# A change to a kernel

A Trainium2 kernel in raw Bass. Each change is traced through the code before it is run; then its result is given, and at the end why.

## The inputs

From the reference program:

~~~python
D_MODEL = 1024
BATCH = 1
SEQ = 1024
DEPTH = 1
D_LRU = 1024
LRU_HEADS = 16
LRU_BW = D_LRU // LRU_HEADS
RG_C = 8.0
CONV_K = 4
D_SSD = 1024
SSD_HEAD_DIM = 64
SSD_HEADS = D_SSD // SSD_HEAD_DIM
SSD_GROUPS = 4
SSD_STATE = 128
SSD_CHUNK = 128
SSD_CONV_DIM = D_SSD + 2 * SSD_GROUPS * SSD_STATE
D_MIX = D_LRU + D_SSD
IN_COLS = 2 * D_LRU + D_SSD + SSD_CONV_DIM + SSD_HEADS
MOE_GROUPS = 4
EXPERTS_PER_GROUP = 8
N_EXPERTS = MOE_GROUPS * EXPERTS_PER_GROUP
TOP_K = 2
D_EXPERT = 512
MOE_BLOCK = 128
EPS = 1e-6
kernel_name = "hybrid_rglru_ssd_hmoe_trunk"
~~~

The reference program's inputs, by name, type and shape:

~~~text
x: float32 [1, 1024, 1024]
norm_mix: float32 [1, 1024]
w_in: float32 [1, 1024, 5136]
lru_conv_w: float32 [1, 4, 1024]
lru_conv_b: float32 [1, 1024]
lru_wa: float32 [1, 16, 64, 64]
lru_ba: float32 [1, 16, 64]
lru_wx: float32 [1, 16, 64, 64]
lru_bx: float32 [1, 16, 64]
lru_lambda: float32 [1, 1024]
lru_norm: float32 [1, 1024]
ssd_conv_w: float32 [1, 4, 2048]
ssd_conv_b: float32 [1, 2048]
ssd_dt_bias: float32 [1, 16]
ssd_a_log: float32 [1, 16]
ssd_d: float32 [1, 16]
ssd_norm: float32 [1, 1024]
w_out: float32 [1, 2048, 1024]
norm_ffn: float32 [1, 1024]
w_coarse: float32 [1, 1024, 4]
b_coarse: float32 [1, 4]
w_fine: float32 [1, 4, 1024, 8]
b_fine: float32 [1, 4, 8]
w_gate: float32 [1, 32, 1024, 512]
w_up: float32 [1, 32, 1024, 512]
w_down: float32 [1, 32, 512, 1024]
final_norm: float32 [1024]
~~~

## The kernel

This version passes the check below. Parts that the changes do not touch are left out, as marked.

~~~python
from contextlib import ExitStack
import numpy as np
import concourse.bass as bass
from concourse import mybir
F32 = mybir.dt.float32
F32R = mybir.dt.float32r
I32 = mybir.dt.int32
ALU = mybir.AluOpType
ACT = mybir.ActivationFunctionType
AX_X = mybir.AxisListType.X
P = 128
D = 1024
SEQ = 1024
KT = D // P
TT = SEQ // P
# ... lines 16 to 20 left out
NE = MG * EG
DE = 512
# ... lines 23 to 37 left out
MAX_OVER = 15
NBLK = NE + MAX_OVER
NS_BLK = NE - 1
CH = KT + DE // P
KD = DE // P
HL = 6
GU_AT, DN_AT = KT - CH, KT
FINAL_AT = NS_BLK * CH + GU_AT
# ... lines 46 to 48 left out
for _n, _s in PV_SIZES.items():
    PV[_n] = sum(PV_SIZES[m] for m in list(PV_SIZES)[:list(PV_SIZES).index(_n)])
# ... lines 51 to 54 left out
    def link(self, ins):
        ins.then_inc(self.sem, 1)
        self.done += 1
        self.eng.wait_ge(self.sem, self.done if self.turn is None else self.turn + self.done)
# ... lines 59 to 63 left out
def link(eng, ins, sem, value):
    ins.then_inc(sem, 1)
    eng.wait_ge(sem, value)
# ... lines 67 to 69 left out
def overflow_blocks(eng, n_over, body):
    def some(lo, hi):
        with eng.Fori(lo, hi) as o:
            with eng.If(n_over > o):
                body(o)
    some(0, 3)
    with eng.If(n_over > 3):
        some(3, MAX_OVER)
def build(nc, a):
    with ExitStack() as ctx:
        def sb(name, shape, dt=F32):
            return ctx.enter_context(nc.sbuf_tensor(name, shape, dt))
        def sem(name):
            return ctx.enter_context(nc.semaphore(name))
        def dram(name, shape):
            return nc.dram_tensor(name, shape, F32).ap()
        acs_d, ea_d = dram("acs_d", [TT, NH, P]), dram("ea_d", [TT, NH, P])
        z_d, hr_d = dram("z_d", [KT, P, SEQ]), dram("hr_d", [KT, P, SEQ])
        h2_d, y_d = dram("h2_d", [SEQ, D]), dram("y_d", [2 * SEQ, D])
        x2_d, wts_d = dram("x2_d", [SEQ, D]), dram("wts_d", [2 * SEQ, 1])
        ps = ctx.enter_context(nc.psum_tensor("ps", [P, 8, 512], F32))
        def pair(b):
            return ps[:, b:b + 2, :].rearrange("p b n -> p (b n)")
        pv = sb("pv", [P, NPV])
        ident = sb("ident", [P, P])
        ones = sb("ones", [P, P])
        prep = sb("prep", [P, 4, 8])
        eps = sb("eps", [P, 2])
        stat = sb("stat", [P, 8, 16])
        cst = sb("cst", [P, 128 + 16 + 8 + 128])
        tri = sb("tri", [P, P])
        tab_i = sb("tab_i", [P, 2, NBLK], I32)
# ... lines 102 to 108 stand in the diff
        mixer = ExitStack()
        def hold(stack, name, shape, dt=F32):
            return stack.enter_context(nc.sbuf_tensor(name, shape, dt))
        XBX = hold(mixer, "XBX", [P, KT, SEQ])
        XBB = hold(mixer, "XBB", [P, KT, SEQ])
        XH = hold(mixer, "XH", [P, KT, SEQ], F32R)
        XL = hold(mixer, "XL", [P, KT, SEQ], F32R)
        T = hold(mixer, "T", [P, 8 * D])
        raw = hold(mixer, "raw", [P, RAW, GR])
        GH = hold(mixer, "GH", [P, SPL, GR], F32R)
        GL = hold(mixer, "GL", [P, SPL, GR], F32R)
        M = hold(mixer, "M", [P, 6912])
        mixer.close()
        def area_of(tile):
            def area(at, *dims):
                n = int(np.prod(dims))
                assert at + n <= tile.shape[1], (at, dims)
                t = tile[:, at:at + n]
                if len(dims) == 2:
                    return t.rearrange("p (a b) -> p a b", b=dims[1])
                if len(dims) == 3:
                    return t.rearrange("p (a b c) -> p a b c", b=dims[1], c=dims[2])
                return t
            return area
        area = area_of(T)
        xall = T[:, :].rearrange("p (t n) -> p t n", n=D)
        STATE, XW, XDT = (area(1024 * k, D) for k in range(3))
        BT, SM = area(3072, NG, P), area(3584, NG, P)
        LQ = [area(4096 + 1024 * q, KT, P) for q in range(2)]
        EAB, ACCL = area(6144, KT, P), area(7168, D)
        HRT = [area(1024 * s, D) for s in (0, 1, 3, 2, 4, 5, 6, 7)]
        area = area_of(M)
# ... lines 141 to 155 left out
        hold(second, "over_x", [P, KT, SEQ])
        YLH = hold(second, "YLH", [P, KT, SEQ], F32R)
        YSH = hold(second, "YSH", [P, KT, SEQ], F32R)
        YSL = hold(second, "YSL", [P, KT, SEQ], F32R)
        YLT = hold(second, "YLT", [P, KT, SEQ], F32R)
# ... lines 161 to 163 left out
        hold(third, "over_x2", [P, KT, SEQ])
# ... lines 165 to 168 left out
        X2 = sb("X2", [P, TT, D])
        ring_dn = sb("ring_dn", [P, KD, D])
        split_b = sb("split_b", [P, 4, D], F32R)
        XB, YB, SGH = sb("XB", [P, D]), sb("YB", [P, D]), sb("SGH", [P, 2 * DE])
        SG, HID = SGH[:, 0:DE], SGH[:, DE:2 * DE]
        XTH, XTL = sb("XTH", [P, D], F32R), sb("XTL", [P, D], F32R)
        HTH, HTL = sb("HTH", [P, DE], F32R), sb("HTL", [P, DE], F32R)
        split_a = sb("split_a", [P, 2, D], F32R)
        late = sb("late", [P, 8, D])
        XBS = [XB[:, :], late[:, 7, :]]
        ring_gu = sb("ring_gu", [P, KT, D])
        split_c = sb("split_c", [P, 6, D], F32R)
        stay = sb("stay", [P, 4864])
        ring = [ring_gu[:, j, :] if j < KT else ring_dn[:, j - KT, :] for j in range(CH)]
# ... lines 183 to 190 left out
        const_in, more_in, late_in = sems("const_in", "more_in", "late_in")
# ... lines 192 to 235 left out
                return t
            return tile
        tile = tiles_of(stay[:, 1024:2048])
        r_M = tile(TT, 2, NE)
        r_rk, r_rid = tile(TT, 2), tile(TT, 2)
        r_cmax, r_m = tile(TT), [tile(TT), tile(TT)]
        r_pos4, r_oh, r_pm = tile(MG), tile(MG), tile(4)
        r_fo, r_f, r_f2, r_pos8, r_o = tile(MG, EG), tile(EG), tile(EG), tile(EG), tile(EG)
        r_sum, r_pre = [tile(NE), tile(NE)], [tile(NE), tile(NE)]
        r_hit = tile(2, NE)
        tile = tiles_of(ring_gu[:, KT - 1, :])
        r_A = [tile(2, P), tile(2, P)]
        r_B = [tile(2, 2, NE), tile(2, 2, NE)]
        tile = tiles_of(late[:, 0:7, :].rearrange("p a n -> p (a n)"))
        r_exp, r_gw, r_w1 = tile(TT * (MG + 1)), tile(TT), tile(TT)
        r_tmp = tile(TT, 2, NE)
        r_cnt, r_nov, r_oinc, r_ost = tile(NE), tile(NE), tile(NE), tile(NE)
        r_J, r_slot, r_os, r_g, r_blk, r_fin = (tile(2 * TT) for _ in range(6))
        r_A2, r_B2 = tile(2 * TT, P), tile(2 * TT, 2, 16)
        r_ge = tile(16, NE)
        r_wt, r_half = tile(P), tile(16)
        wr_ready, tr0_mm, tr1_mm, x2t0, x2t1 = sems(
            "wr_ready", "tr0_mm", "tr1_mm", "x2t0", "x2t1")
        rt_arg, rt_exp, rk_in, rk_mm, cnt_mm, ab_in, tab_used, tab_ready = sems(
            "rt_arg", "rt_exp", "rk_in", "rk_mm", "cnt_mm", "ab_in", "tab_used", "tab_ready")
        rank_bank = lambda t: 2 if t < TT - 1 else 0
        ov_in, ov_mm, ov_ready, xb_zero = sems("ov_in", "ov_mm", "ov_ready", "xb_zero")
        wch_in = [sem(f"wch_in{j}") for j in range(CH)]
        xb_in = [sem("xb_in0"), sem("xb_in1")]
        hi_made, lo_made, ch_used, xb_mm, xt_hi, xt_lo, sg_act, hid_ready = map(
            sem, ("hi_made", "lo_made", "ch_used", "xb_mm", "xt_hi", "xt_lo", "sg_act",
                  "hid_ready"))
        hidt_mm, ht_hi, ht_lo, yb_act, y_out = map(
# ... lines 269 to 279 stand in the diff
        row_in, row_from = xb_in[0], 16 * (NE // 2)
        wt_ready, wt_mm, wt_done = wr_ready, nm_mm, dg_ready
        diag_act, diag_from, sum_mm, sum_from = x2t1, TT, cnt_mm, 1
        x3_ready, dev3, o_ready, out_done = map(
            sem, ("x3_ready", "dev3", "o_ready", "out_done"))
        block = ctx.enter_context(nc.Block())
        def param(name, i):
            return pv[:, PV[name] + i:PV[name] + i + 1]
        def xb(j):
            return XBX[:, j, :] if j < KT else XBB[:, j - KT, :]
        def chunk_of(c):
            return slice(c * P, (c + 1) * P)
        s3 = lambda t, n=P: t.rearrange("p (a n) -> p a n", n=n)
        x_bank = lambda i: 2 if i >= Z_LAST else 2 * (i % 2)
        y_bank = lambda i: 0 if i >= Z_LAST else 2 - 2 * (i % 2)
        first_next = 2 * (2 * KT + 2)
        @block.sync
        def _(sp):
            def x_tile(t):
                sp.dma_start(xall[:, t, :], a["x"][t]).then_inc(x_in[t], 16)
            def granule(at):
                if at < N_GR:
                    name, i = TILES[at // 2]
                    row = {"dt": 0, "z": 1 + 5 * i, "u": 2 + 5 * i, "g": 5 + 5 * i,
                           "xbc": 3 + 5 * (i // 2) + i % 2}[name] * 2 + at % 2
                    source = a["win"][row]
                else:
                    source = a["wout"][at - N_GR]
                sp.dma_start(raw[:, at % RAW, :], source).then_inc(g_in[at % RAW], 16)
            def after(at):
                if at + RAW < N_GR + N_W:
                    sp.wait_ge(g_lo, at + 1)
                    granule(at + RAW)
            sp.dma_start(ident[:, :], a["ident"]).then_inc(const_in, 16)
            sp.dma_start(pv[:, :], a["pv"]).then_inc(const_in, 16)
            x_tile(0)
            for t in range(1, 5):
                x_tile(t)
            for at in range(RAW):
# ... lines 319 to 323 left out
            sp.dma_start(cst[:, :], a["cst"]).then_inc(late_in, 16)
# ... lines 325 to 332 left out
            for at in range(first_next):
                after(at)
                if at == 13:
                    sp.wait_ge(sp_exp, 5)
                    for rows, to in ((ACS, acs_d), (EA, ea_d)):
                        sp.dma_start(to.rearrange("c r l -> r c l"),
                                     rows.rearrange("r (c l) -> r c l", l=P)
# ... lines 340 to 401 left out
            for m in range(N_W):
# ... lines 403 to 407 left out
                for t in range(m - 2, m - 1) if 2 <= m < 7 else range(5, TT) if m == 7 else ():
                    sp.wait_ge(sqs, t + 1)
                    sp.wait_ge(ysl_done, t + 1)
                    sp.dma_start(X2[:, t, :], a["x"][t]).then_inc(x_in[t], 16)
                if m == 18:
                    sp.wait_ge(ss_mm, 2)
                    sp.wait_ge(yll_done, 8)
                    sp.dma_start(wr, a["wr"]).then_inc(late_in, 16)
                    sp.dma_start(nrow, a["nrow"].partition_broadcast(P)).then_inc(late_in, 16)
# ... lines 417 to 419 left out
            for t in range(TT):
                sp.wait_ge(x2_done, t + 1)
                sp.dma_start(x2_d[P * t:P * (t + 1), :], X2[:, t, :]).then_inc(x2_out, 16)
# ... lines 423 to 430 left out
            def load(j, e):
                sp.dma_start(ring[j], a["moe"][bass.ds(e * CH + j, 1)].rearrange(
                    "a p n -> p (a n)")).then_inc(wch_in[j], 16)
            for j in range(KT):
                sp.wait_ge(lo_made, j + 1)
                sp.dma_start(ring[j], a["moe"][CH + j]).then_inc(wch_in[j], 16)
            def block_loads(b, e, before):
                for j in range(KT):
                    sp.wait_ge(lo_made, b * CH + (GU_AT - CH + j + 1))
                    load(j, e)
                for j in range(KT, CH):
                    sp.wait_ge(lo_made, b * CH + (DN_AT - 2 * CH + j + 1))
                    load(j, before)
            with sp.Fori(2, NS_BLK) as e:
                block_loads(e, e, e - 1)
            sp.wait_ge(wt_done, 2)
            sp.dma_start(wts_d.rearrange("(r p) o -> r (p o)", p=P), r_wt[0:2 * TT, :]
                         ).then_inc(wts_out, 16)
            sp.wait_ge(ov_ready, 1)
            n_over = sp.value_load(over_i[0:1, 17:18], min_val=0, max_val=MAX_OVER)
            def overflow_block(o):
                before = sp.value_load(over_i[0:1, bass.ds(o, 1)], min_val=0, max_val=NE - 1)
                e = sp.value_load(over_i[0:1, bass.ds(o + 1, 1)], min_val=0, max_val=NE - 1)
                block_loads(o + NS_BLK, e, before)
            overflow_blocks(sp, n_over, overflow_block)
            before = sp.value_load(over_i[0:1, bass.ds(n_over, 1)], min_val=0, max_val=NE - 1)
            for j in range(KT):
                sp.wait_ge(lo_made, n_over * CH + (FINAL_AT - CH + j + 1))
                sp.dma_start(ring[j], a["moe"][(NE - 1) * CH + j]).then_inc(wch_in[j], 16)
            for j in range(KT, CH):
                sp.wait_ge(lo_made, n_over * CH + (FINAL_AT - KD + j - KT + 1))
                load(j, before)
            for j in range(KT, CH):
                sp.wait_ge(lo_made, n_over * CH + (FINAL_AT + KD + j - KT + 1))
                sp.dma_start(ring[j], a["moe"][(NE - 1) * CH + j]).then_inc(wch_in[j], 16)
            sp.wait_ge(wts_out, wts_from + 16)
# ... lines 467 to 478 stand in the diff
            def granule_mms(at, bank, halves, ks=range(KT // 2)):
                q, w = at % 2, at % SPL
                pe.wait_ge(g_lo, at + 1)
                for k in ks:
                    col = slice(k * P, (k + 1) * P)
                    kk = q * (KT // 2) + k
                    for n, (wp, x) in enumerate(((GH, XH), (GH, XL), (GL, XH))):
                        for h in halves:
                            mm = pe.matmul(ps[:, bank + h, :], wp[:, w, col],
                                           x[:, kk, h * 512:(h + 1) * 512],
                                           start=(kk == 0 and n == 0),
                                           stop=(kk == KT - 1 and n == 2))
                return mm
            def project(tile, bank):
                for q in range(2):
                    granule_mms(AT[tile] + q, bank, (0, 1)).then_inc(g_used, 1)
            def keep_warm(count, bank):
                for _ in range(count):
                    pe.matmul(ps[:, bank, 0:P], ones[:, :], ones[:, :], start=True, stop=True)
            pe.wait_ge(ones_ready, 1)
            keep_warm(10, 5)
            pe.wait_ge(const_in, 32)
            pe.wait_ge(dg_ready, 1)
            for h in range(2):
                mm = pe.matmul(ps[:, 6 + h, :], ones[:, :], DG[:, h * 512:(h + 1) * 512],
                               start=True, stop=True)
            mm.then_inc(nm_mm, 1)
            keep_warm(6, 5)
            for t in range(TT):
                if t >= 2:
                    pe.wait_ge(xl_ready, t - 1)
                pe.wait_ge(xn_ready, t + 1)
                for k in range(KT):
# ... lines 512 to 517 left out
            keep_warm(6, 5)
# ... lines 519 to 521 left out
            for j in range(2 * KT):
# ... lines 523 to 531 left out
                elif j == 2:
# ... lines 533 to 537 left out
                elif j == 3:
# ... lines 539 to 639 left out
            def product(y, w, t, bank, at, first, last):
                cols = slice(t * P, (t + 1) * P)
                for m, (yp, wp) in enumerate(((y[0], w[0]), (y[0], w[1]), (y[1], w[0]))):
                    mm = pe.matmul(ps[:, bank, :], yp[:, cols], wp,
                                   start=(first and m == 0), stop=(last and m == 2))
# ... lines 645 to 651 left out
            for n in range(3 * KT):
                k, group = n % KT, n // KT
                at = W_ORDER.index(n) if group == 2 else n
# ... lines 655 to 665 left out
                elif n == 2 * KT:
# ... lines 667 to 689 left out
            def last_quarter(t, q):
                for k in (2 * q, 2 * q + 1):
                    if t == 0:
                        pe.wait_ge(g_lo, N_GR + W_ORDER.index(3 * KT + k) + 1)
# ... lines 694 to 698 left out
            def turn_x2(t, half):
# ... lines 700 to 704 left out
                for k in range(4):
                    col = (4 * half + k) * P
                    mm = pe.transpose(ps[:, 4 + half, k * P:(k + 1) * P],
                                      X2[:, t, col:col + P], ident[:, :])
# ... lines 709 to 739 left out
            pe.wait_ge(late_in, 48)
# ... lines 741 to 768 left out
            keep_warm(22, 4)
# ... lines 770 to 787 left out
            def split_product(bank, hi, lo, k, at, slot, last):
                pe.wait_ge(lo_made, at + 1)
                rows = slice(k * P, (k + 1) * P)
                for n, (x, w) in enumerate(((hi, WH), (hi, WL), (lo, WH))):
                    for h in range(2):
                        mm = pe.matmul(ps[:, bank + h, :], x[:, rows],
                                       w[slot % HL][:, h * 512:(h + 1) * 512],
                                       start=(k == 0 and n == 0), stop=(last and n == 2))
                mm.then_inc(ch_used, 1)
# ... lines 797 to 801 left out
            def down(b, at, slot):
                pe.wait_ge(ht_lo, b + 1)
                wait(pe, yb_act, b)
                for k in range(KD):
                    split_product(5, HTH, HTL, k, at + k, slot + k, k == KD - 1)
            def turn_hidden(b):
                pe.wait_ge(hid_ready, b + 1)
                for k in range(KD):
                    mm = pe.transpose(ps[:, 4, k * P:(k + 1) * P], HID[:, k * P:(k + 1) * P],
                                      ident[:, :])
                mm.then_inc(hidt_mm, 1)
            keep_warm(24, 4)
            turn_rows(0, 1)
            keep_warm(8, 4)
            gate_up(0, 0, 0)
            turn_rows(1, 1)
            turn_hidden(0)
            def turn(b, buf, loads):
                gate_up(b, b * CH + GU_AT, GU_AT)
                turn_rows(buf, loads)
                down(b - 1, b * CH + DN_AT - CH + KT, DN_AT - CH + KT)
                turn_hidden(b)
            turn(1, 0, 2)
            overflow_table()
            pe.wait_ge(wt_ready, 2)
            pe.transpose(ps[0:2 * TT, 7, P:2 * P], wts[:, :, :].rearrange("p k t -> p (k t)"),
                         ident[:, :]).then_inc(wt_mm, 1)
            with pe.Fori(1, NE // 2 - 1) as i:
                turn(i * 2, 1, i + 1)
                turn(i * 2 + 1, 0, i + 2)
            turn(NS_BLK - 1, 1, NE // 2)
            n_over = pe.value_load(over_i[0:1, 17:18], min_val=0, max_val=MAX_OVER)
            def overflow_block(o):
                turn(o + NS_BLK, 1, o + (NE // 2 + 1))
            overflow_blocks(pe, n_over, overflow_block)
            last, at = n_over + NS_BLK, n_over * CH + FINAL_AT
# ... lines 838 to 851 stand in the diff
                              stop=False)
                    for k in range(2):
                        mm = pe.matmul(ps[:, bank + h, :], DIAG[:, 2 * n + k, :],
                                       YL[t][:, k, cols], start=False, stop=(k == 1))
                mm.then_inc(sum_mm, 1)
            for t in BY_PE:
                token_sum(t)
        @block.scalar
        def _(act):
            st = Steps(act, act_step)
            act.wait_ge(par_done, 1)
            act.activation(stat[:, 6, 0:1], eps[:, 0:1], ACT.Sqrt)
            def squares(t):
                act.wait_ge(x_in[t], 16)
                st.link(act.activation(junk, xall[:, t, :], ACT.Square,
                                       accum_out=stat[:, 0, t:t + 1]))
                act.activation(stat[:, 1, t:t + 1], stat[:, 0, t:t + 1], ACT.Sqrt,
                               bias=eps[:, 0:1], scale=1.0 / D).then_inc(dev_ready, 1)
            def upper(t):
                act.wait_ge(xt_ready, t + 1)
                act.activation(XH[:, :, t * P:(t + 1) * P], s3(pair(2 * (t % 2))), ACT.Copy
                               ).then_inc(xh_ready, 1)
            for t in range(TT + 2):
                if t < TT:
                    squares(t)
                if t >= 2:
                    upper(t - 2)
            act.wait_ge(g_used, 2)
            link(act, act.activation(VR, pair(4)[0:NH, :], ACT.Copy), vr_ready, 1)
            act.wait_ge(more_in, 32)
            st.link(act.activation(hrow[:, 1, :], hrow[:, 1, :], ACT.Exp))
            def conv_tile(j):
# ... lines 884 to 921 left out
            def lru_gates(i):
                one = slice(i, i + 1)
                wait(act, lru_g, i)
                for n, g in enumerate((0, 1) if i < Z_LAST else (1, 0)):
# ... lines 926 to 928 left out
                    link(act, act.activation(TI if g else TR, pair(y_bank(i) if g else 6),
                                             ACT.Tanh, bias=prep[:, g, one], scale=0.5),
                         gate_act, 2 * i + n + 1)
                wait(act, accl, i)
                st.link(act.activation(AA, TR, ACT.Exp, bias=prep[:, 2, one],
                                       scale=prep[:, 2, one]))
                st.link(act.activation(TR, TR, ACT.Tanh, bias=prep[:, 3, one],
                                       scale=prep[:, 3, one]))
# ... lines 937 to 1006 left out
            for t in range(TT):
# ... lines 1008 to 1011 left out
                st.link(act.activation(JUNK, X2[:, t, :], ACT.Square,
# ... lines 1013 to 1018 left out
            def to_hi(j, b, at, slot):
                act.wait_ge(wch_in[j], b * 16 + 16)
                if not (isinstance(at, int) and at < HL):
                    act.wait_ge(ch_used, at + (1 - HL))
                act.activation(WH[slot % HL], ring[j], ACT.Copy).then_inc(hi_made, 1)
            def gates(b, used):
                act.wait_ge(ch_used, used)
# ... lines 1026 to 1034 left out
            def rows_out(b, used):
                act.wait_ge(ch_used, used)
                wait(act, y_out, b * 16)
                act.activation(YB[:, :], pair(5), ACT.Copy).then_inc(yb_act, 1)
# ... lines 1039 to 1057 left out
            def turn(b):
                for j in range(KT // 2, KT):
                    to_hi(j, b, b * CH + (GU_AT + j), GU_AT + j)
                for j in range(KT, CH):
                    to_hi(j, b - 1, b * CH + (DN_AT - CH + j), DN_AT - CH + j)
                gates(b, b * CH + (GU_AT + KT))
                rows_hi(b + 1)
                for j in range(KT // 2):
                    to_hi(j, b + 1, b * CH + (CH + GU_AT + j), GU_AT + j)
                hidden_hi(b)
                rows_out(b - 1, b * CH + DN_AT)
            turn(1)
            with act.Fori(2, NS_BLK) as b:
                turn(b)
            n_over = act.value_load(over_i[0:1, 17:18], min_val=0, max_val=MAX_OVER)
            def overflow_block(o):
                turn(o + NS_BLK)
            overflow_blocks(act, n_over, overflow_block)
            last, at = n_over + NS_BLK, n_over * CH + FINAL_AT
            for j in range(KT, CH):
                to_hi(j, last - 1, at + (j - KD), GU_AT + j - KD)
            for j in range(KT // 2, KT):
                to_hi(j, last, at + (j + KD), GU_AT + j + KD)
            rows_out(last - 1, at + 2 * KD)
            for j in range(KT, CH):
                to_hi(j, last, at + (j + KD), GU_AT + j + KD)
            gates(last, at + 3 * KD)
            hidden_hi(last)
            act.wait_ge(lo_made, at + 4 * KD)
            for n, t in enumerate(BY_PE):
                for k in range(2):
                    act.activation(DIAG[:, 2 * n + k, :], ident[:, :], ACT.Copy,
                                   scale=wts[:, k, t:t + 1]).then_inc(diag_act, 1)
            for t in ORDER:
                if t in BY_PE:
# ... lines 1093 to 1098 stand in the diff
                act.activation(stat[:, 5, t:t + 1], stat[:, 4, t:t + 1], ACT.Sqrt,
                               bias=eps[:, 0:1], scale=1.0 / D).then_inc(dev3, 1)
        @block.vector
        def _(dve):
            st = Steps(dve, dve_step)
            st.link(dve.memset(eps[:, 0:1], EPS))
            dve.memset(row_w[:, :], 0.0)
            dve.memset(eps[:, 1:2], 1e-30).then_inc(par_done, 1)
            link(dve, dve.memset(ones[:, :], 1.0), ones_ready, 1)
            dve.wait_ge(const_in, 32)
            link(dve, dve.tensor_tensor(
                s3(DG), ident[:, :].unsqueeze(1).to_broadcast([P, KT, P]),
                pv[:, PV["norm_mix"]:PV["norm_mix"] + KT].unsqueeze(2).to_broadcast([P, KT, P]),
                ALU.mult), dg_ready, 1)
            def lower(t):
                dve.wait_ge(xh_ready, t + 1)
                cols = slice(t * P, (t + 1) * P)
                dve.tensor_tensor(XL[:, :, cols], s3(pair(2 * (t % 2))),
                                  XH[:, :, cols].bitcast(F32), ALU.subtract
                                  ).then_inc(xl_ready, 1)
            for t in range(TT + 2):
                if t < TT:
                    dve.wait_ge(dev_ready, t + 1)
                    st.link(dve.reciprocal(stat[:, 2, t:t + 1], stat[:, 1, t:t + 1]))
                    if t == 0:
                        dve.wait_ge(nm_mm, 1)
                    if t >= 3:
                        dve.wait_ge(xt_ready, t - 2)
                    dve.scalar_tensor_tensor(xn[t % 3], xall[:, t, :], stat[:, 2, t:t + 1],
                                             pair(6), ALU.mult, ALU.mult).then_inc(xn_ready, 1)
                if t >= 2:
                    lower(t - 2)
            def softplus_tail(v, e, s, s2, p, out):
# ... lines 1132 to 1147 left out
            def conv_taps(acc, bank, w, done, count):
                for back in (1, 2, 3):
                    ins = dve.scalar_tensor_tensor(
                        acc[:, back:], pair(bank)[:, 0:SEQ - back], w(3 - back), acc[:, back:],
# ... lines 1152 to 1359 left out
            for m in range(3 * TT):
                t, cols = m % TT, slice(0, 512) if m // TT != 1 else slice(512, D)
                x2, part = X2[:, t, cols], m // (2 * TT) * TT
# ... lines 1363 to 1369 left out
                elif m >= 2 * TT:
# ... lines 1371 to 1373 left out
            dve.wait_ge(late_in, 48)
# ... lines 1375 to 1379 left out
            for t in range(TT):
# ... lines 1381 to 1383 left out
                x2 = X2[:, t, 512:D]
# ... lines 1385 to 1396 left out
                link(dve, dve.scalar_tensor_tensor(H2[t % 2], X2[:, t, :], stat[:, 2, t:t + 1],
# ... lines 1398 to 1459 left out
            def overflow_table():
# ... lines 1461 to 1471 left out
                dve.memset(over[:, 0:1], NS_BLK - 1.0)
# ... lines 1473 to 1477 left out
                st.link(dve.tensor_scalar(r_half, own, SEQ - 8192.0, -2.0 * SEQ, ALU.is_ge,
                                          ALU.mult))
                st.link(dve.scalar_tensor_tensor(tab_o[:, :], own, SEQ + 8192.0, r_half, ALU.add,
                                                 ALU.add))
                dve.tensor_copy(r_wt[0:2 * TT, :], ps[0:2 * TT, 7, P:2 * P]).then_inc(wt_done, 1)
                link(dve, dve.tensor_scalar(
                    tab_i[:, :, NS_BLK:NBLK], ps[:, 7, 2 * NE:3 * NE].rearrange(
# ... lines 1485 to 1522 left out
                    to_lo(j, b * CH + (CH + GU_AT + j), GU_AT + j)
                hidden_lo(b)
            weights()
            turn(1)
            overflow_table()
            with dve.Fori(2, NS_BLK) as b:
                turn(b)
            n_over = dve.value_load(over_i[0:1, 17:18], min_val=0, max_val=MAX_OVER)
            def overflow_block(o):
                turn(o + NS_BLK)
            overflow_blocks(dve, n_over, overflow_block)
            last, at = n_over + NS_BLK, n_over * CH + FINAL_AT
            for j in range(KT, CH):
                to_lo(j, at + (j - KD), GU_AT + j - KD)
            for j in range(KT // 2, KT):
                to_lo(j, at + (j + KD), GU_AT + j + KD)
            for j in range(KT, CH):
                to_lo(j, at + (j + KD), GU_AT + j + KD)
            hidden(last)
            hidden_lo(last)
            dve.wait_ge(x2_out, x2_from + 16 * TT)
            def token_sum(t):
                dve.wait_ge(x_in[t], 16 * 3)
                for k in range(2):
                    ins = dve.scalar_tensor_tensor(X2[:, t, :], YL[t][:, k, :],
                                                   wts[:, k, t:t + 1], X2[:, t, :],
                                                   ALU.mult, ALU.add)
                    if k == 0:
                        st.link(ins)
                    else:
                        ins.then_inc(x3_ready, 1)
            def row_sum():
                dve.wait_ge(row_in, row_from + 16 * 5)
                st.link(dve.scalar_tensor_tensor(ROW_X, ROW_Y, row_w[:, 1:2], ROW_X, ALU.mult,
                                                 ALU.add))
                dve.wait_ge(ch_used, at + 4 * KD)
                dve.scalar_tensor_tensor(ROW_X, pair(5), row_w[:, 0:1], ROW_X, ALU.mult, ALU.add
                                         ).then_inc(x3_ready, 1)
            def normalized(n):
                t = ORDER[n]
                dve.wait_ge(dev3, n + 1)
                st.link(dve.reciprocal(stat[:, 6, t:t + 1], stat[:, 5, t:t + 1]))
                out = X2[:, t, :] if t < TT else ROW_X
                dve.scalar_tensor_tensor(out, pair(PE_BANK[t]) if t in BY_PE else out,
                                         stat[:, 6, t:t + 1], nrow[:, D:2 * D],
                                         ALU.mult, ALU.mult).then_inc(o_ready, 1)
            token_sum(0)
            token_sum(1)
# ... lines 1571 to 1581 stand in the diff
            one = ones[:, 0:1]
            def split(at):
                n = W_ORDER[at - N_GR] if at >= N_GR else None
                r = at % RAW
                hi, lo = (g[:, at % SPL, :] for g in (GH, GL))
                pool.wait_ge(g_in[r], 16 * (at // RAW + 1))
                if n is None:
                    wait(pool, g_used, at + 1 - SPL)
                elif n >= 3 * KT:
                    pool.wait_ge(pass_mm, 2 * TT)
                    hi, lo = (LW[:, q, n - 3 * KT, :] for q in range(2))
                else:
                    n = n if n >= 2 * KT else at - N_GR
                    hi, lo = (g[:, n % SPL, :] for g in (GH, GL))
                    if n < SPL:
                        pool.wait_ge(g_used, N_GR + n + 1 - SPL)
                    elif (n - SPL) % KT == KT - 1:
                        pool.wait_ge(pass_mm, n - SPL + 1)
                    else:
                        pool.wait_ge(g_used, N_GR + (n - SPL) // KT * (KT - 1)
                                     + (n - SPL) % KT + 1)
                st.link(pool.tensor_tensor(hi, raw[:, r, :], one.to_broadcast([P, GR]),
                                           ALU.mult))
                pool.tensor_tensor(lo, raw[:, r, :], hi.bitcast(F32), ALU.subtract
                                   ).then_inc(g_lo, 1)
            def decays(c, q):
                pool.wait_ge(l_in[q], 16 * (c + 1))
                pool.tensor_tensor(LQ[q], LQ[q], colv[:, 0, c, KT * q:KT * (q + 1)].unsqueeze(2)
                                   .to_broadcast([P, KT, P]), ALU.subtract
                                   ).then_inc(diff_ready, 1)
            def skip_term(c):
                pool.wait_ge(xp_mm, c + 1)
                y = XBX[:, :, chunk_of(c)]
                pool.tensor_tensor(y, y, pv[:, PV["ssd_d"]:PV["ssd_d"] + KT].unsqueeze(2)
                                   .to_broadcast([P, KT, P]), ALU.mult).then_inc(xd_ready, 1)
            def add_squares(acc, part, first, ready, done, count):
                pool.wait_ge(ready, count)
                if first:
                    ins = pool.tensor_tensor(acc, part, one.to_broadcast([P, D]), ALU.mult)
# ... lines 1621 to 1650 left out
            def gather(b, buf, turned):
                wait(pool, xb_mm, turned)
                st.link(pool.tensor_copy(idx_g[:, buf:buf + 1], tab_i[:, 1, bass.ds(b, 1)]))
                pool.tensor_tensor(pad[:, 0:1], one, one, ALU.mult)
                pool.indirect_dma_start(
                    out=XBS[buf], out_offset=None, in_=h2_d,
                    in_offset=bass.IndirectOffsetOnAxis(ap=idx_g[:, buf:buf + 1], axis=0),
                    bounds_check=SEQ - 1, oob_is_err=False).then_inc(xb_in[buf], 16)
            def scatter(b):
                pool.wait_ge(yb_act, b + 1)
                wait(pool, y_out, b * 16)
                st.link(pool.tensor_copy(idx_s[:, :], tab_i[:, 0, bass.ds(b, 1)]))
                pool.tensor_tensor(pad[:, 1:2], one, one, ALU.mult)
                pool.indirect_dma_start(
                    out=y_d, out_offset=bass.IndirectOffsetOnAxis(ap=idx_s[:, 0:1], axis=0),
                    in_=YB[:, :], in_offset=None, bounds_check=2 * SEQ - 1,
                    oob_is_err=False).then_inc(y_out, 16)
# ... lines 1668 to 1678 left out
                gather(i * 2 + 4, 0, i * 2 + 3)
                scatter(i * 2)
            st.end(NE // 2 - 3)
            gather(NS_BLK, 1, NS_BLK - 1)
            scatter(NS_BLK - 4)
            scatter(NS_BLK - 3)
            n_over = pool.value_load(over_i[0:1, 17:18], min_val=0, max_val=MAX_OVER)
            links = st.done
            def overflow_block(o):
                st.done = links
                st.begin(o, 2)
                gather(o + NE, 1, o + NE)
                scatter(o + (NS_BLK - 2))
            overflow_blocks(pool, n_over, overflow_block)
            st.turn, st.done = n_over * 2, links
            def last_rows(col, out, source, count):
                pool.indirect_dma_start(
                    out=out, out_offset=None, in_=source,
                    in_offset=bass.IndirectOffsetOnAxis(ap=idx_f[:, col:col + 1], axis=0),
                    bounds_check=count - 1, oob_is_err=False).then_inc(row_in, 16)
            pool.wait_ge(xb_mm, NS_BLK)
            pool.wait_ge(x2_out, x2_from + 16 * TT)
            pool.wait_ge(wts_out, wts_from + 16)
            pool.tensor_copy(idx_f[:, 0:1], tab_i[:, 1, bass.ds(n_over + NS_BLK, 1)])
            pool.tensor_copy(idx_f[:, 1:2], tab_i[:, 0, bass.ds(n_over + NS_BLK, 1)])
            st.link(pool.tensor_copy(idx_f[:, 2:3], tab_o[:, bass.ds(n_over, 1)]))
            pool.tensor_tensor(pad[:, 2:3], one, one, ALU.mult)
            pool.indirect_dma_start(
                out=y_d, out_offset=bass.IndirectOffsetOnAxis(ap=idx_f[:, 1:2], axis=0),
                in_=X2[:, 0, :], in_offset=None, bounds_check=2 * SEQ - 1,
                oob_is_err=False).then_inc(row_in, 16)
            last_rows(0, ROW_X, x2_d, SEQ)
# ... lines 1711 to 1731 stand in the diff
def kernel(**inputs):
    import concourse.bacc as bacc
    from concourse.bass_utils import run_bass_kernel_spmd
    f = {k: np.asarray(v) for k, v in inputs.items()}
    rows = lambda v: v.reshape(-1, P).T
    w_in = f["w_in"][0]
    w_dt = np.concatenate([w_in[:, DT_COL:], np.zeros((D, P - NH), np.float32)], axis=1)
    tiles = np.concatenate([w_in[:, :DT_COL], w_dt], axis=1).reshape(2, KT // 2, P, -1, P)
    tiles = tiles.transpose(3, 0, 2, 1, 4).reshape(-1, 2, P, GR)
    lru, gate, z, xbc, dt = 0, 8, 16, 24, 40
    order = [dt, z]
    for i in range(8):
        order += [lru + i, xbc + 2 * i, xbc + 2 * i + 1, gate + i, z + i + 1]
    win = tiles[order[:-1]].reshape(N_GR, P, GR)
    wblk = np.zeros((KT, P, 2, P), np.float32)
    for g, name in enumerate(("lru_wa", "lru_wx")):
        for q in range(2):
            s = slice(HD * q, HD * (q + 1))
            wblk[:, s, g, s] = f[name][0].reshape(KT, 2, HD, HD)[:, q]
    pv = np.concatenate([
        rows(f["norm_mix"][0]), rows(f["lru_conv_w"][0]), rows(f["lru_conv_b"][0]),
        rows(f["lru_ba"][0].reshape(-1)), rows(f["lru_bx"][0].reshape(-1)),
        rows(f["lru_lambda"][0]), rows(f["lru_norm"][0]), rows(f["ssd_norm"][0]),
        rows(f["ssd_conv_w"][0]), rows(f["ssd_conv_b"][0]),
        rows(np.repeat(f["ssd_d"][0], HD))], axis=1)
    hpar = np.stack([f["ssd_dt_bias"][0], f["ssd_a_log"][0]])
    wout = f["w_out"][0].reshape(2, KT, P, 2, 512).transpose(0, 3, 1, 2, 4).reshape(-1, P, 512)
    wout = wout[W_ORDER]
    fine = f["w_fine"][0].transpose(1, 0, 2).reshape(D, NE)
    wr = np.concatenate([f["w_coarse"][0], fine], axis=1).reshape(KT, P, NR).transpose(1, 0, 2)
    nrow = np.concatenate([f["norm_ffn"][0], f["final_norm"], f["b_coarse"][0],
                           f["b_fine"][0].reshape(-1)])
    gu = np.stack([f["w_gate"][0].reshape(NE, KT, P, DE), f["w_up"][0].reshape(NE, KT, P, DE)],
                  axis=3).reshape(NE, KT, P, 2 * DE)
    moe = np.concatenate([gu, f["w_down"][0].reshape(NE, DE // P, P, D)], axis=1)
    n = np.arange(P, dtype=np.float32)
    tok = np.arange(TT)[None, :] * P + np.arange(P)[:, None]
    cst = np.concatenate([
        np.broadcast_to(n, (P, P)), tok + 1, SEQ + tok + 1,
        np.broadcast_to(EG - np.arange(EG), (P, EG)), n[:, None] < n[None, :]],
        axis=1).astype(np.float32)
# ... lines 1773 to 1785 left out
    return r.results[0]["out_x"].reshape(1, SEQ, D)
~~~

## The check

Each version is built for the chip and then run in the instruction-level simulator with its race detector on. The run must end, and the outputs must be finite and agree with the reference within bounds. A version can fail by a data race, a semaphore race, a deadlock, NaN or inf, wrong values, a read of memory that it has not written, or a refusal by the build. The simulator fills memory that was never written with NaN and refuses most reads of bytes that still belong to an earlier tile.

## Change 1, to the kernel above

~~~diff
--- before.py
+++ after.py
@@ -102,7 +102,7 @@
         over = sb("over", [P, 18])
         over_i = sb("over_i", [P, 18], I32)
         wts = sb("wts", [P, 2, TT])
-        pad = sb("pad", [P, 4])
+        pad = sb("pad", [P, 5])
         row_w, tab_o, idx_f = sb("row_w", [P, 2]), sb("tab_o", [P, 16], I32), sb("idx_f", [P, 4], I32)
         idx_t = sb("idx_t", [P, TT], I32)
         idx_g, idx_s = sb("idx_g", [P, 2], I32), sb("idx_s", [P, 1], I32)
@@ -269,11 +269,13 @@
             sem, ("hidt_mm", "ht_hi", "ht_lo", "yb_act", "y_out"))
         YL = [late[:, 2 * t:2 * t + 2, :] for t in range(3)]
         YL += [ring_gu[:, 2 * t:2 * t + 2, :] for t in range(4)] + [ring_dn[:, 0:2, :]]
-        DIAG = ring_dn[:, 2, 0:6 * P].rearrange("p (n c) -> p n c", c=P)
+        DIAG = ring_dn[:, 2:4, :].rearrange("p a (n c) -> p (a n) c", c=P)
         FSQ, ROW_X, ROW_Y = late[:, 6, :], XBS[0], XBS[1]
         ORDER = [0, 1, TT, 2, 3, 4, 5, 6, 7]
-        BY_PE = (2, 4, 6)
-        PE_BANK = {2: 2, 4: 0, 6: 2}
+        N_EARLY = 6
+        BY_PE = (2, 4, 5, 6, 7)
+        PE_BANK = {2: 2, 4: 0, 5: 2, 6: 0, 7: 5}
+        PE_AFTER = {5: 2, 6: 4, 7: TT}
         ON_DVE = [t for t in ORDER if t not in BY_PE]
         x2_out, x2_from = z_out, 16 * (TT - 1)
         wts_out, wts_from = scr_out, 32
@@ -467,12 +469,17 @@
             sp.wait_ge(row_in, row_from + 16 * 4)
             sp.wait_ge(y_out, n_over * 16 + NS_BLK * 16)
             for t in range(TT):
-                if 3 <= t < 7:
+                if t == N_EARLY:
+                    sp.wait_ge(y_out, n_over * 16 + NE * 16)
+                elif 3 <= t < 7:
                     sp.wait_ge(lo_made, n_over * CH + (FINAL_AT + (KD if t < 5 else KD + KT)))
                 elif t == 7:
                     sp.wait_ge(lo_made, n_over * CH + (FINAL_AT + 3 * KD + 2))
                 sp.dma_start(YL[t], y_d.rearrange("(k t p) d -> t p k d", p=P, k=2)[t]
                              ).then_inc(x_in[t], 16)
+            for t in range(N_EARLY, TT):
+                sp.wait_ge(o_ready, ORDER.index(t) + 1)
+                sp.dma_start(a["out"][t], X2[:, t, :]).then_inc(out_done, 16)
             sp.wait_ge(out_done, 16 * (TT + 1))
         @block.tensor
         def _(pe):
@@ -838,14 +845,18 @@
             gate_up(last, at, GU_AT, range(KD))
             down(last - 1, at + KD, GU_AT + KD)
             gate_up(last, at + 2 * KD, GU_AT + 2 * KD, range(KD, KT))
+            keep_warm(8, 7)
             turn_hidden(last)
+            keep_warm(5, 7)
             down(last, at + 3 * KD, GU_AT + 3 * KD)
             def token_sum(t):
                 n, bank = BY_PE.index(t), PE_BANK[t]
                 pe.wait_ge(x_in[t], 16 * 3)
                 pe.wait_ge(diag_act, diag_from + 2 * n + 2)
-                if n == 2:
-                    pe.wait_ge(o_ready, ORDER.index(BY_PE[0]) + 1)
+                if t in PE_AFTER:
+                    pe.wait_ge(o_ready, ORDER.index(PE_AFTER[t]) + 1)
+                if t == TT - 1:
+                    pe.wait_ge(yb_act, last + 1)
                 for h in range(2):
                     cols = slice(h * 512, (h + 1) * 512)
                     pe.matmul(ps[:, bank + h, :], ident[:, :], X2[:, t, cols], start=True,
@@ -1093,6 +1104,8 @@
                     act.wait_ge(sum_mm, sum_from + BY_PE.index(t) + 1)
                     rows = pair(PE_BANK[t])
                 else:
+                    if t == 1:
+                        rows_out(last, at + 4 * KD)
                     act.wait_ge(x3_ready, ON_DVE.index(t) + 1)
                     rows = X2[:, t, :] if t < TT else ROW_X
                 st.link(act.activation(FSQ, rows, ACT.Square, accum_out=stat[:, 4, t:t + 1]))
@@ -1571,11 +1584,9 @@
             normalized(0)
             row_sum()
             normalized(1)
-            for n in (1, 2, 3):
-                token_sum(2 * n + 1)
-                normalized(2 * n)
-                normalized(2 * n + 1)
-            normalized(TT)
+            token_sum(3)
+            for n in range(2, TT + 1):
+                normalized(n)
         @block.gpsimd
         def _(pool):
             st = Steps(pool, pool_step)
@@ -1711,21 +1722,32 @@
             last_rows(1, row_w[:, 0:1], wts_d, 2 * SEQ)
             last_rows(2, row_w[:, 1:2], wts_d, 2 * SEQ)
             scatter(n_over + (NS_BLK - 2))
+            st.link(pool.tensor_scalar(idx_f[:, 3:4], idx_f[:, 0:1], N_EARLY * P, 8192,
+                                       ALU.is_lt, ALU.mult))
+            st.link(pool.tensor_tensor(idx_f[:, 3:4], idx_f[:, 3:4], idx_f[:, 1:2], ALU.add))
             scatter(n_over + (NS_BLK - 1))
             pool.wait_ge(xb_mm, n_over + (NS_BLK + 1))
             pool.wait_ge(y_out, n_over * 16 + NS_BLK * 16)
             pool.wait_ge(row_in, row_from + 16 * 4)
             pool.tensor_tensor(pad[:, 3:4], one, one, ALU.mult)
             last_rows(2, ROW_Y, y_d, 2 * SEQ)
+            pool.wait_ge(yb_act, n_over + (NS_BLK + 1))
+            pool.tensor_tensor(pad[:, 4:5], one, one, ALU.mult)
+            pool.indirect_dma_start(
+                out=y_d, out_offset=bass.IndirectOffsetOnAxis(ap=idx_f[:, 3:4], axis=0),
+                in_=YB[:, :], in_offset=None, bounds_check=2 * SEQ - 1,
+                oob_is_err=False).then_inc(y_out, 16)
             st.turn = None
             for n, t in enumerate(ORDER):
+                if t in range(N_EARLY, TT):
+                    continue
                 pool.wait_ge(o_ready, n + 1)
                 rows, index = ((X2[:, t, :], idx_t[:, t:t + 1]) if t < TT
                                else (ROW_X, idx_f[:, 0:1]))
                 pool.indirect_dma_start(
                     out=a["out"].rearrange("t p d -> (t p) d"),
                     out_offset=bass.IndirectOffsetOnAxis(ap=index, axis=0),
-                    in_=rows, in_offset=None, bounds_check=SEQ - 1,
+                    in_=rows, in_offset=None, bounds_check=N_EARLY * P - 1,
                     oob_is_err=False).then_inc(out_done, 16)
             pool.wait_ge(out_done, 16 * (TT + 1))
             pool.wait_ge(scr_out, 32)
~~~

### Trace

1. Hunks in order.
 - `pad` grows from 4 to 5 columns.
 - `DIAG` moves from one row of `ring_dn` to rows 2 and 3. `BY_PE` becomes (2,4,5,6,7), `PE_BANK` gains 5→2, 6→0, 7→5, and `PE_AFTER` and `N_EARLY = 6` are new.
 - Sync: the YL[6] load waits on `y_out`, and out[6] and out[7] become plain DMAs.
 - PE: `keep_warm` on bank 7, and new waits in `token_sum`.
 - ACT: `rows_out(last, at + 4 * KD)` before t == 1; it reads pair(5), writes YB and increments `yb_act`.
 - DVE: only tokens 0, 1, 3 and the row sum stay there.
 - Pool: two index operations on `idx_f[:, 3:4]`, a YB scatter to `y_d`, two skipped outputs, and bounds 767.

2. DIAG capacity. Five tiles times two diagonals times 128 is 1280 columns; `ring_dn[:, 2:4, :]` has 2048. The highest index used is 2*4+1 = 9, so both rows of `ring_dn` are touched. ACT executes `act.wait_ge(lo_made, at + 4 * KD)` before writing, so the last four down chunks have been split. YL[7] is rows 0:2 and does not overlap.

3. Counts for `diag_act` and `sum_mm`. ACT makes 10 diagonals, and PE waits `diag_from + 2*n + 2` for n = 0..4, the last being +10. ACT waits `sum_from + 1..5`, and PE increments `sum_mm` five times in `BY_PE` order. ORDER visits 2,4,5,6,7 in that same order, so they match.

4. `x3_ready`. ON_DVE is [0,1,TT,3]. DVE runs token_sum(0), token_sum(1), row_sum, token_sum(3), so values 1..4 match `ON_DVE.index(t) + 1`. `normalized` runs n = 0, 1, 2..8, and `o_ready` follows ORDER.

5. Can PE reuse its banks? Token 5 in bank 2 waits `o_ready` 4 (t = 2 normalized, which itself follows ACT's Square through dev3). Token 6 in bank 0 waits 6 (t = 4). Token 7 in banks 5 and 6 waits `o_ready` 3, hence after the DVE row_sum read, and `yb_act` last+1, hence after the ACT copy. Every PE overwrite is ordered after both readers.

6. Is there a cycle? ACT's `rows_out(last)` needs `ch_used` = at+16 and `y_out` = 16*(n_over+31). PE's down(last) needs `yb_act` ≥ last, given by rows_out(last-1), and `ht_lo`, given by hidden_lo(last) before any token sum. Pool's scatter of block n_over+30 supplies the `y_out` value. The new scatter needs `yb_act` = n_over+32, which is last+1. Sync's t = 6 wait is 16*(n_over+32), met by that scatter. Nothing in this chain returns to YL[6], so there is no deadlock.

7. YL[6] lost its `lo_made` wait. `y_out` at n_over+32 implies `yb_act`, then `ch_used` = at+16, and PE waited `lo_made` for each such chunk, so `ring_gu` rows 6:8 are free.

8. New index values. An early token (row below 768) gets idx_f[:,1] + 8192, above 2047, so it is dropped; a late token keeps its y_d row. Both operations end in `st.link`, so Pool waits for each before its reader. Columns 0 to 2 stay unchanged. Padding values come from lines left out.

9. Does the new y_d scatter clash with loads? It writes rows whose token is at least 768, while YL[0..5] read tokens below 768. The ROW_Y gather reads the same tokens' other slot. YL[6] and YL[7] follow the `y_out` wait. The earlier X2 scatter to the same rows is covered by `row_in` at row_from+64. By actual rows nothing overlaps.

10. Output writes. Pool's bound of 767 drops late rows of ROW_X; sync writes tiles 6 and 7 after `o_ready` 8 and 9. Seven Pool writes and two sync writes make 16*9 on `out_done`.

11. `keep_warm(8, 7)` and `keep_warm(5, 7)` write bank 7 columns 0:128. The printed earlier readers of bank 7 are in DVE's overflow_table, which precedes the DVE increments of `lo_made` that PE has since waited for. Whether the left-out lines use bank 7 late is not visible.

12. Who reads pair(5) after down(last)? Previously only DVE: `dve.wait_ge(ch_used, at + 4 * KD)` and then `scalar_tensor_tensor(ROW_X, pair(5), ...)`. Now ACT also does `act.wait_ge(ch_used, used)` with used = at + 4*KD, `wait(act, y_out, b * 16)`, and `act.activation(YB[:, :], pair(5), ACT.Copy)`. Both cover banks 5 and 6 on all four quadrants.

13. Is there an order between these two reads? From ACT to DVE: `normalized(0)` waits dev3 = 1, given by ACT's t = 0 Sqrt, issued before rows_out. `row_sum` waits `row_in` at row_from+80; Pool issues that fifth DMA before its own wait on `yb_act`. So no DVE wait includes the ACT copy. `normalized(1)` waits dev3 = 2, but it comes after row_sum.

14. From DVE to ACT: rows_out stands before `act.wait_ge(x3_ready, 2)`, and row_sum's increment is the third of `x3_ready`. ACT's earlier wait was `x3_ready` 1. `y_out` at 16*last comes from block last-1. Neither direction is ordered, and both engines can be parked on the same `ch_used` value and start together.

15. Is read against read harmless? The Trainium skill's PSUM page states that ScalarE and VectorE may not access one bank and quadrant at once, reads against reads included; it raises `PSUM_COLLISION` and colliding reads return wrong data. PE was given waits for both readers, but the readers have none for each other.

16. Weighing. Waits, counts, indices and the buffer moves close. The one open place is the unordered ACT copy and DVE row_sum on banks 5 and 6, released by the same semaphore value. It is a PSUM bank conflict if the detector counts two readers; both bytes are only read there, so a detector that needs a write would let it through. The forecast is a data race by bank conflict, with real doubt.

Verdict before the run: it fails with a data race (chance of passing: 45 in 100).

### Result

The version failed with a data race.

~~~text
PsumBankConflict: PSUM bank conflict (core 0): DVE READ(ps) and the earlier Activation READ(ps) both use PSUM bank 5, partitions 0-31, and nothing orders them: the earlier instruction is Activation instruction #784 and engine DVE is only synchronized with Activation instructions through #783.
Prior Instruction I-7160 : ACT Activation wait:S[y_out]>=R[Activation_tmp_7085] out=[dt.float32@YB_set:[[1024, 128], [1, 1024]]] in=[dt.float32@ps_set+2560:[[4096, 128], [1, 1024]], 0, 1, 0] func=ActivationFunctionType.Copy  update:S[yb_act]++1
Current Instruction I-8876 : DVE TensorScalarPtr wait:S[ch_used]>=R[DVE_tmp_8849] out=[dt.float32@XB_set:[[1024, 128], [1, 1024]]] in=[dt.float32@ps_set+2560:[[4096, 128], [1, 1024]], dt.float32@row_w_set:[[2, 128], [1, 1]], dt.float32@XB_set:[[1024, 128], [1, 1024]]] op0=AluOpType.mult reverse0=False op1=AluOpType.add reverse1=False apply_transpose=False is_tensor_scalar_addr=False is_scalar_tensor_tensor=True is_tensor_tensor_scan=False negate_second_output=False  update:S[x3_ready]++1
~~~

## Trying a fix

Steps 12 to 14 found it: Activation #784 (I-7160) is the `yb_act` copy of `pair(5)`, I-8876 is DVE's read in `row_sum`, and DVE knows Activation only through #783. One order must be supplied; a `yb_act` wait in `row_sum` keeps `rows_out` and its scatter early.

~~~diff
--- before.py
+++ after.py
@@ -1570,4 +1570,5 @@
                                                  ALU.add))
                 dve.wait_ge(ch_used, at + 4 * KD)
+                dve.wait_ge(yb_act, last + 1)
                 dve.scalar_tensor_tensor(ROW_X, pair(5), row_w[:, 0:1], ROW_X, ALU.mult, ALU.add
                                          ).then_inc(x3_ready, 1)
~~~

`rows_out(last)` brings `yb_act` to last+1, its final value, so DVE reads banks 5 and 6 only after the copy. ACT needs just `x3_ready` 1, `ch_used` and the `y_out` of block last-1, none of which follows `row_sum`, so no cycle forms. The remaining risk is a hidden fault: the late `y_d` scatter beside the `YL` loads, if rows are not told apart, bank 7 uses in left-out lines, or padding indices. Chance of passing: 80 in 100.

The patched version stopped with an error in the simulator.

~~~text
RuntimeError: Attempt to update semaphore #250 out_done but it's being used by a software dma
~~~

### A second try, on top of the first

The bank conflict is no longer reported; another fault that it hid shows. The message refuses an update of `out_done`, semaphore #250, because a software DMA uses it. Pool issues `indirect_dma_start` for tiles 0 to 5 and `ROW_X`, each with `then_inc(out_done, 16)`. The change's `sp.dma_start(a["out"][t], X2[:, t, :]).then_inc(out_done, 16)` lets sync's hardware DMA raise the same semaphore. Before the change only Pool did. A repair can give sync's two writes a semaphore of their own kind. `x_in[t]` is raised by sync's DMAs in the printed lines, stands at 16*3 after the `YL[t]` load, and PE waits for that before `o_ready` can come, so a fourth increment is ordered. It needs no new semaphore. `out_done` then counts 16*(N_EARLY + 1).

~~~diff
--- before.py
+++ after.py
@@ -480,6 +480,8 @@
             for t in range(N_EARLY, TT):
                 sp.wait_ge(o_ready, ORDER.index(t) + 1)
-                sp.dma_start(a["out"][t], X2[:, t, :]).then_inc(out_done, 16)
-            sp.wait_ge(out_done, 16 * (TT + 1))
+                sp.dma_start(a["out"][t], X2[:, t, :]).then_inc(x_in[t], 16)
+            for t in range(N_EARLY, TT):
+                sp.wait_ge(x_in[t], 16 * 4)
+            sp.wait_ge(out_done, 16 * (N_EARLY + 1))
         @block.tensor
         def _(pe):
@@ -1751,5 +1753,5 @@
                     in_=rows, in_offset=None, bounds_check=N_EARLY * P - 1,
                     oob_is_err=False).then_inc(out_done, 16)
-            pool.wait_ge(out_done, 16 * (TT + 1))
+            pool.wait_ge(out_done, 16 * (N_EARLY + 1))
             pool.wait_ge(scr_out, 32)
 def kernel(**inputs):
~~~

Pool alone now raises `out_done`, by seven writes to 112, and sync alone raises `x_in[6]` and `x_in[7]` to 64, after `o_ready` 8 and 9, so after PE's waits for 48. Both final waits are met and all nine writes are awaited. The remaining risk is a further hidden fault: `out` or `y_d` rows judged as overlapping, an unseen use of `x_in`, or wrong values from padding. Chance of passing: 84 in 100.

The patched version passed the check.

The run confirms that both messages are gone with the two patches together; the patched version was not run on a chip. The patch cures both faults: the two reads of `pair(5)` are ordered, and `out_done` belongs to Pool's DMAs alone. It gives up only the overlap of the ACT copy with DVE's last `row_sum` step. The `ch_used` wait kept in `row_sum` is implied by the new `yb_act` wait and could go.

## Why change 1 failed

The deciding rule is in the Trainium skill's PSUM page, and the simulator applies it: two engines may not access one bank and quadrant together, reads against reads included. On a chip an overlap would do harm, since colliding reads mostly return wrong data. Before the change DVE was the only late reader of `pair(5)`, so its wait for PE was enough.

The second rule comes from the simulator's message: sync's hardware DMA may not update a semaphore that Pool's software DMAs are using. Before the change all nine output writes were Pool's.

The trace in hindsight. The forecast before the first run was right, and by the right cause: steps 12 to 14 decided it. The result settles step 16's doubt about a detector that needs a write: this one counts two reads.

One sentence of step 11 is too narrow. It puts the printed earlier readers of bank 7 in DVE's `overflow_table`, but `pair(6)` also covers bank 7, and DVE's `scalar_tensor_tensor(xn[t % 3], ...)` and ACT's `lru_gates` read it. Both belong to the far earlier mixer phase, and no message concerns bank 7.

Step 10 adds seven Pool writes and two sync writes to 16*9 on `out_done`. The sum is right, but the step asks only whether the count is met, not whether a software and a hardware DMA may raise one semaphore. The run of the first try shows that they may not here. Step 16's statement that the bank conflict is the one open place therefore goes too far, and the first try's forecast missed the same point.

Steps 8, 9 and 11 rested partly on left-out lines: padding indices, slot contents and late use of bank 7. The patched version passed with those parts of the change unaltered.

To carry over. When a change adds a second engine's read of a PSUM bank in a quadrant that another engine reads, check that one read is ordered after the other and that the two do not merely wait for the same producer's semaphore value. When it moves some DMAs to another queue, check not only the total on their semaphore but also which kinds of DMA raise it.
